# A change to a kernel

A Trainium2 kernel in Tile. Each change is traced through the code before it is run; then its result is given, and at the end why.

## The inputs

From the reference program:

~~~python
D_MODEL = 1024
BATCH = 1
SEQ = 512
DEPTH = 1
D_HEAD = 64
NSA_HEADS = 8
NSA_KV_HEADS = 2
NSA_GROUP = NSA_HEADS // NSA_KV_HEADS
D_NSA = NSA_HEADS * D_HEAD
D_KV = NSA_KV_HEADS * D_HEAD
N_BRANCH = 3
N_GATES = NSA_HEADS * N_BRANCH
CMP_BLOCK = 32
CMP_STRIDE = 16
CMP_HIDDEN = 256
SEL_BLOCK = 64
SEL_TOPK = 16
WINDOW = 512
Q_BLOCK = 64
GMLP_GROUPS = 8
GMLP_GROUP_DIM = 64
D_GMLP = GMLP_GROUPS * GMLP_GROUP_DIM
CHUNK = 128
D_MIX = D_NSA + D_GMLP
D_PROJ = D_NSA + 6 * D_KV + N_GATES + 2 * D_GMLP
SPLITS = (D_NSA, D_NSA + D_KV, D_NSA + 2 * D_KV, D_NSA + 3 * D_KV, D_NSA + 4 * D_KV, D_NSA + 5 * D_KV, D_NSA + 6 * D_KV, D_NSA + 6 * D_KV + N_GATES)
REL_BUCKETS = 32
REL_MAX_DIST = 128
D_FF = 2816
CONV_WIDTH = 3
EPS = 1e-6
NEG_INF = -1e30
FORCED_SCORE = 1e4
kernel_name = "hybrid_nsa_sgu_convffn_block"
_first_inputs = setup_inputs
_narrow_inputs = setup_inputs
~~~

The reference program's inputs, by name, type and shape:

~~~text
x: float32 [1, 512, 1024]
rel_bias: float32 [32, 8]
attn_norm: float32 [1, 1024]
w_in: float32 [1, 1024, 2328]
q_norm: float32 [1, 64]
k_norm_cmp: float32 [1, 64]
k_norm_slc: float32 [1, 64]
k_norm_win: float32 [1, 64]
cmp_pe_k: float32 [1, 32, 64]
cmp_w1_k: float32 [1, 2048, 256]
cmp_b1_k: float32 [1, 256]
cmp_w2_k: float32 [1, 256, 64]
cmp_pe_v: float32 [1, 32, 64]
cmp_w1_v: float32 [1, 2048, 256]
cmp_b1_v: float32 [1, 256]
cmp_w2_v: float32 [1, 256, 64]
sgu_norm: float32 [1, 512]
sgu_w: float32 [1, 8, 128, 128]
sgu_b: float32 [1, 8, 128]
w_out: float32 [1, 1024, 1024]
ffn_norm: float32 [1, 1024]
w_up: float32 [1, 1024, 5632]
conv_w: float32 [1, 3, 5632]
conv_b: float32 [1, 5632]
w_down: float32 [1, 2816, 1024]
~~~

## The kernel

This version passes the check below.

~~~python
import math
from contextlib import ExitStack
import numpy as np
import concourse.bass as bass
import concourse.tile as tile
from concourse import mybir
F32 = mybir.dt.float32
FR = mybir.dt.float32r
AF = mybir.ActivationFunctionType
OP = mybir.AluOpType
AX = mybir.AxisListType
T, D = 512, 1024
NT, KD = T // 128, D // 128
H, G, R, DH = 8, 2, 4, 64
FF = 2816
NF = FF // 128
EPS = 1e-6
NEG = -1e30
NB = (T - 32) // 16 + 1
CW = 528
GP, AS = 1, 1
BW = 656
SPLIT = {"q": (0, 512), "kc": (512, 128), "vc": (640, 128), "ks": (768, 128), "vs": (896, 128), "kw": (1024, 128),
         "vw": (1152, 128), "gl": (1280, 24), "u": (1304, 512), "v": (1816, 512)}
COLS = {}
_n = 0
for _name, _w in (("an", KD), ("fn", KD), ("qn", 1), ("kn", 3), ("b1", 4), ("pe", 32), ("sb", H), ("cv", 4 * 2 * NF)):
    COLS[_name] = (_n, _w)
    _n += _w
NCOLS = _n
CI, CM, CF = 0, 128, 256
NCONST = 256 + 2 * NB
def block_kernel(tc, xp, cols, consts, onehot, rel, sgn, sgw, win, w1, w2, wout, wup, wdn, outT):
    nc = tc.nc
    V, S, P, TE, LD = nc.vector, nc.scalar, nc.gpsimd, nc.tensor, nc.sync
    ctx = ExitStack()
    main = ctx.enter_context(tc.tile_pool(name="main", bufs=1))
    stream = ctx.enter_context(tc.tile_pool(name="stream", bufs=3))
    dram = ctx.enter_context(tc.tile_pool(name="dram", bufs=1, space=bass.MemoryType.DRAM))
    psum = ctx.enter_context(tc.tile_pool(name="psum", bufs=1, space=bass.MemoryType.PSUM))
    BANKS = {"acc": 2, "qk": 2, "tr": 2, "pv": 2}
    def bank(tag, shape=None):
        return psum.tile(shape or [128, 512], F32, name=tag, tag=tag, bufs=BANKS[tag])
    def f(ap):
        return ap.bitcast(F32)
    def split(hi, lo, src, eng=None):
        S.activation(hi, src, AF.Copy)
        (eng or V).tensor_tensor(lo, src, f(hi), OP.subtract)
    def split_scaled(hi, lo, src, scale):
        S.activation(hi, src, AF.Identity, scale=scale)
        V.scalar_tensor_tensor(lo, src, scale, f(hi), op0=OP.mult, op1=OP.subtract)
    def load_w(src, shape, eng=None):
        raw = stream.tile([128] + shape, F32, name="w_raw", tag="raw", bufs=3)
        LD.dma_start(raw, src)
        hi = stream.tile([128] + shape, FR, name="w_hi", tag="hi", bufs=3)
        lo = stream.tile([128] + shape, FR, name="w_lo", tag="lo", bufs=3)
        split(hi, lo, raw, eng)
        return hi, lo
    order = [(win["A"][p], [2, 512]) for p in range(1, 4)] + [(win["B"][p], [2, 256]) for p in range(4)]
    order += [(win["C"][p], [2, 280]) for p in range(4)]
    order += [(win["H"][c][p], [4, 256], P if c > 0 and GP else V) for c in range(5) for p in range(2)]
    order += [(wout[h][p], [4, 256], P if h and GP else V) for h in (1, 0) for p in range(4)]
    order += [(wup[j], [KD, 128]) for j in range(2 * NF)]
    order += [(wdn[h][p], [2, 512]) for h in range(2) for p in range(NF // 2)]
    ready = []
    def next_w(ahead=1):
        while len(ready) <= ahead and order:
            ready.append(load_w(*order.pop(0)))
        return ready.pop(0)
    def mm3(out, st, mv, first, last):
        TE.matmul(out, st[0], mv[0], start=first, stop=False)
        TE.matmul(out, st[0], mv[1], start=False, stop=False)
        TE.matmul(out, st[1], mv[0], start=False, stop=last)
    col = main.tile([128, NCOLS], F32, name="col")
    LD.dma_start(col, cols)
    def C(name, j=0, n=1):
        o = COLS[name][0]
        return col[:, o + j:o + j + n]
    cst = main.tile([128, NCONST], F32, name="cst")
    ident = cst[:, CI:CI + 128]
    half = main.tile([128, 16], F32, name="half")
    P.memset(half, -0.5)
    ones = main.tile([128, 2], F32, name="ones")
    P.memset(ones, 1.0)
    def rsqrt(dst, src, mean):
        n = src.shape[-1]
        p = src.shape[0]
        V.tensor_scalar(dst, src, mean, EPS, op0=OP.mult, op1=OP.add)
        P.tensor_tensor(dst, dst, half[:p, :n], OP.pow)
    att_s = ExitStack()
    att = att_s.enter_context(tc.tile_pool(name="att", bufs=1))
    ht = (main.tile([128, KD, T], FR, name="ht_hi", tag="a16"), main.tile([128, KD, T], FR, name="ht_lo", tag="b16"))
    QT = att.tile([128, H, T], FR, name="QT")
    KT = att.tile([128, 2, G, 2, T], FR, name="KT")
    KC = att.tile([128, G, 2, 32], FR, name="KC")
    VT = att.tile([128, NT, 2, G, 2, DH], FR, name="VT")
    VC = att.tile([32, G, 2, DH], FR, name="VC")
    bias = att.tile([128, H, CW], F32, name="bias")
    gates = att.tile([128, NT, 24], F32, name="gates")
    rstd = main.tile([128, NT], F32, name="rstd")
    qg = att.tile([128, 1], F32, name="qg")
    wbuf = att.tile([128, 2, 2, 4, 256], FR, name="wbuf", tag="oa")
    uvp_s = ExitStack()
    uvp = uvp_s.enter_context(tc.tile_pool(name="uvp", bufs=1))
    u_t = uvp.tile([128, NT, 512], F32, name="u_t")
    s1_s = ExitStack()
    s1 = s1_s.enter_context(tc.tile_pool(name="s1", bufs=1, side="right"))
    sc_s = ExitStack()
    sc = sc_s.enter_context(tc.tile_pool(name="sc", bufs=1))
    w = (stream.tile([128, 2, 512], FR, name="w_hi", tag="hi", bufs=3),
         stream.tile([128, 2, 512], FR, name="w_lo", tag="lo", bufs=3))
    ssq = s1.tile([128, T], F32, name="ssq")
    wA = [w]
    raw = stream.tile([128, 2, 512], F32, name="w_raw", tag="raw", bufs=3)
    for k in range(KD):
        xk = s1.tile([128, T], F32, name="xk", bufs=4)
        LD.dma_start(xk, xp[k])
        if k < 2:
            LD.dma_start(raw[:, k], win["A"][0][:, k])
            split(w[0][:, k], w[1][:, k], raw[:, k])
        elif k % 2 == 0:
            wA.append(next_w(0))
        split_scaled(ht[0][:, k, :], ht[1][:, k, :], xk, C("an", k))
        if k == 0:
            S.activation(ssq, xk, AF.Square)
        else:
            S.activation(xk, xk, AF.Square)
            V.tensor_tensor(ssq, ssq, xk, OP.add)
    LD.dma_start(cst, consts)
    def proj(n, acc, w=None, between=()):
        between = iter(between)
        for p in range(KD // 2):
            hi, lo = w[p] if w else next_w()
            for i in range(NT):
                for q in range(2):
                    k = 2 * p + q
                    s = slice(i * 128, (i + 1) * 128)
                    mm3(acc[i][:, :n], (ht[0][:, k, s], ht[1][:, k, s]), (hi[:, q, :], lo[:, q, :]),
                        k == 0, k == KD - 1)
            for _ in range(2):
                next(between, None)
    oh = s1.tile([33, BW], F32, name="oh")
    LD.dma_start(oh, onehot)
    rb = s1.tile([33, H], F32, name="rb")
    LD.dma_start(rb[:32], rel)
    P.memset(rb[32:33], NEG)
    accs = [bank("acc"), bank("acc"), bank("qk"), bank("qk")]
    proj(512, accs, wA)
    pss = bank("pv")
    for i in range(NT):
        TE.matmul(pss[:, i:i + 1], ssq[:, i * 128:(i + 1) * 128], ones[:, :1], start=True, stop=True)
    tmp = s1.tile([128, NT], F32, name="rs_t")
    V.tensor_copy(tmp, pss[:, :NT])
    rsqrt(rstd, tmp, 1.0 / D)
    V.tensor_scalar(qg, C("qn"), DH ** -0.5, None, op0=OP.mult)
    bsb = s1.tile([H, BW], F32, name="bsb")
    for o, n in ((0, 512), (512, BW - 512)):
        pb = bank("tr")
        TE.matmul(pb[:H, :n], rb, oh[:, o:o + n], start=True, stop=True)
        V.tensor_copy(bsb[:, o:o + n], pb[:H, :n])
    bd = dram.tile([H, 128, BW], F32, name="bd")
    LD.dma_start(bd, bsb[:, None, :].to_broadcast([H, 128, BW]))
    for h in range(H):
        LD.dma_start(bias[:, h], bass.AP(tensor=bd.tensor, offset=bd.offset + h * 128 * BW + 127,
                                         ap=[[BW - 1, 128], [1, CW]]))
    for i in range(NT):
        s = slice(i * 128, (i + 1) * 128)
        pr = s1.tile([128, 2, 2, G, DH], F32, name="prA", tag="t2k", bufs=3)
        S.activation(pr.rearrange("p a b g d -> p (a b g d)"), accs[i], AF.Copy, scale=rstd[:, i:i + 1])
        kk = pr[:, 0].rearrange("p b g d -> p (b g) d")
        sq = s1.tile([128, 4, DH], F32, name="ksq", tag="t1k", bufs=2)
        S.activation(sq, kk, AF.Square)
        ss = s1.tile([128, 4], F32, name="kss", bufs=2)
        V.tensor_reduce(ss, sq, AX.X, OP.add)
        rsqrt(ss, ss, 1.0 / DH)
        kn = s1.tile([128, 4, 2, DH], F32, name="kn", tag="t2k", bufs=3)
        pt = bank("tr")
        for j in range(4):
            V.tensor_scalar(kn[:, j], kk[:, j][:, None, :].to_broadcast([128, 2, DH]), ss[:, j:j + 1], None, op0=OP.mult)
            TE.transpose(pt[:, j * 128:(j + 1) * 128], kn[:, j].rearrange("p u d -> p (u d)"), ident)
        for br in range(2):
            t3 = pt[:, br * 256:br * 256 + 256].rearrange("p (g t) -> p g t", g=G)
            split_scaled(KT[:, br, :, 0, s], KT[:, br, :, 1, s], t3, C("kn", 1 + br))
        split(VT[:, i, :, :, 0], VT[:, i, :, :, 1], pr[:, 1])
    TTr = sc.tile([128, 2, 8, G, 32], F32, name="TTr")
    w2t = sc.tile([128, 2, 2, DH], F32, name="w2t")
    st32 = sc.tile([32, 2, G, DH], F32, name="st32")
    def compress(kv):
        tv = sc.tile([128, 16, G, NB], F32, name="tv")
        for hf in range(2):
            P.tensor_tensor(tv[:, hf * 8:hf * 8 + 8], TTr[:, kv, :, :, hf:hf + NB],
                            C("pe", 16 * kv + 8 * hf, 8)[:, :, None, None].to_broadcast([128, 8, G, NB]), OP.add)
        tt = sc.tile([128, 16, 2, G, NB], FR, name="tt", bufs=2)
        split(tt[:, :, 0], tt[:, :, 1], tv)
        yield
        ph = bank("pv")
        for c in range(4):
            raw = stream.tile([128, 4, 256], F32, name="w_raw", tag="raw", bufs=3)
            LD.dma_start(raw, w1[kv][c])
            hi, lo = wbuf[:, c % 2, 0], wbuf[:, c % 2, 1]
            split(hi, lo, raw)
            for q in range(4):
                s = 4 * c + q
                lh = tt[:, s].rearrange("p l g n -> p (l g n)")
                TE.matmul(ph[:4 * NB, :256], lh, hi[:, q, :], start=(s == 0), stop=False)
                TE.matmul(ph[:4 * NB, :256], lh, lo[:, q, :], start=False, stop=(s == 15))
            yield
        hs = sc.tile([4 * NB, 256], F32, name="hs", tag="hs")
        V.tensor_copy(hs, ph[:4 * NB, :256])
        pf = ph[:, 256:384]
        gh = sc.tile([128, 2, 2 * NB], F32, name="gh", tag="hs")
        for q in range(2):
            TE.matmul(pf[:, q * 64:q * 64 + 2 * NB], hs[:, q * 128:(q + 1) * 128], cst[:4 * NB, CF:CF + 2 * NB],
                      start=True, stop=True)
        for q in range(2):
            S.activation(gh[:, q], pf[:, q * 64:q * 64 + 2 * NB], AF.Gelu_apprx_tanh, bias=C("b1", 2 * kv + q))
        po = ph[:, 384:512]
        for g in range(G):
            for q in range(2):
                TE.matmul(po[:NB, g * DH:(g + 1) * DH], gh[:, q, g * NB:(g + 1) * NB], w2t[:, kv, q],
                          start=(q == 0), stop=(q == 1))
        V.tensor_copy(st32[:NB, kv], po[:NB, :128].rearrange("p (g d) -> p g d", g=G))
        if kv == 1:
            split(VC[:, :, 0], VC[:, :, 1], st32[:, 1])
            return
        ksq = sc.tile([32, G, DH], F32, name="kcsq", tag="hs")
        S.activation(ksq, st32[:, 0], AF.Square)
        kss = sc.tile([32, G], F32, name="kcss")
        V.tensor_reduce(kss, ksq, AX.X, OP.add)
        rsqrt(kss, kss, 1.0 / DH)
        kcn = sc.tile([32, G, 2, DH], F32, name="kcn", tag="hs")
        for g in range(G):
            V.tensor_scalar(kcn[:, g], st32[:, 0, g][:, None, :].to_broadcast([32, 2, DH]), kss[:, g:g + 1], None,
                            op0=OP.mult)
        pt = ph[:, 256:320]
        for g in range(G):
            TE.transpose(pt[:, g * 32:(g + 1) * 32], kcn[:, g].rearrange("p u d -> p (u d)"), ident[:32, :32])
        split_scaled(KC[:, :, 0], KC[:, :, 1], pt[:, :64].rearrange("p (g n) -> p g n", g=G), C("kn", 0))
    LD.dma_start(w2t, w2)
    P.memset(st32, 0.0)
    accs = [bank("acc"), bank("acc"), bank("qk"), bank("qk")]
    proj(256, accs)
    for i in range(NT):
        pr = s1.tile([128, 256], F32, name="prB", tag="t2k", bufs=3)
        S.activation(pr, accs[i][:, :256], AF.Copy, scale=rstd[:, i:i + 1])
        pt = bank("tr")
        for kv in range(2):
            TE.transpose(pt[:, kv * 128:(kv + 1) * 128], pr[:, kv * 128:(kv + 1) * 128], ident)
        for kv in range(2):
            src = pt[:, kv * 128:(kv + 1) * 128].rearrange("p (a s u) -> p u s a", s=8, u=2)
            for g in range(G):
                for u in range(2):
                    e = S.copy if u else V.tensor_copy
                    e(TTr[u * 64:(u + 1) * 64, kv, :, g, i * 8:(i + 1) * 8], src[g * 64:(g + 1) * 64, u])
    accs = [bank("acc"), bank("acc"), bank("qk"), bank("qk")]
    proj(280, accs)
    def q_prep(pool, i, g, acc):
        s = slice(i * 128, (i + 1) * 128)
        pr = pool.tile([128, R, DH], F32, name="prC", tag="t1k", bufs=4)
        S.activation(pr.rearrange("p h d -> p (h d)"), acc[:, :256], AF.Copy, scale=rstd[:, i:i + 1])
        sq = pool.tile([128, R, DH], F32, name="qsq", tag="t1k", bufs=4)
        S.activation(sq, pr, AF.Square)
        ss = pool.tile([128, R], F32, name="qss", bufs=2)
        V.tensor_reduce(ss, sq, AX.X, OP.add)
        rsqrt(ss, ss, 1.0 / DH)
        V.tensor_tensor(pr, pr, ss[:, :, None].to_broadcast([128, R, DH]), OP.mult)
        pt = acc[:, :256] if g else bank("tr")
        for j in range(2):
            TE.transpose(pt[:, j * 128:(j + 1) * 128], pr[:, 2 * j:2 * j + 2].rearrange("p h d -> p (h d)"), ident)
        p3 = pt[:, :256].rearrange("p (j t) -> p j t", j=2)
        for u in range(2):
            a, b = slice(u * 64, u * 64 + 64), slice((1 - u) * 64, (1 - u) * 64 + 64)
            hs = slice(g * R + u, g * R + R, 2)
            S.activation(QT[a, hs, s], p3[a], AF.Identity, scale=qg[a])
            V.scalar_tensor_tensor(QT[b, hs, s], p3[a], qg[a], f(QT[a, hs, s]), op0=OP.mult, op1=OP.subtract)
    def half_chunk():
        w = [next_w(), next_w()]
        for i in range(NT):
            s = slice(i * 128, (i + 1) * 128)
            acc = bank("acc")
            for k in range(KD):
                hi, lo = w[k // 4]
                mm3(acc[:, :256], (ht[0][:, k, s], ht[1][:, k, s]), (hi[:, k % 4], lo[:, k % 4]), k == 0, k == KD - 1)
            yield i, acc
    for i in range(NT):
        q_prep(sc, i, 0, accs[i])
        V.tensor_scalar(gates[:, i], accs[i][:, 256:280], rstd[:, i:i + 1], None, op0=OP.mult)
    V.tensor_scalar(gates, gates, -1.0, 80.0, op0=OP.mult, op1=OP.min)
    S.activation(gates, gates, AF.Exp)
    V.tensor_scalar(gates, gates, 1.0, None, op0=OP.add)
    V.reciprocal(gates, gates)
    V.memset(gates[:31, 0, :].rearrange("p (h b) -> p h b", b=3)[:, :, 0:1], 0.0)
    def u_chunk(c):
        for i, acc in half_chunk():
            S.activation(u_t[:, i, c * 256:(c + 1) * 256], acc[:, :256], AF.Copy, scale=rstd[:, i:i + 1])
            yield
    def q_chunk():
        for i, acc in half_chunk():
            q_prep(sc, i, 1, acc)
            yield
    qc = q_chunk()
    for kv in range(2):
        for n, _ in enumerate(compress(kv)):
            if n % 2 == 0:
                next(qc, None)
    for _ in qc:
        pass
    sc_s.close()
    s1_s.close()
    s2_s = ExitStack()
    s2 = s2_s.enter_context(tc.tile_pool(name="s2", bufs=1, side="right", reuse_waits="tile"))
    pl_s, pr_s = ExitStack(), ExitStack()
    big_p = pl_s.enter_context(tc.tile_pool(name="big_p", bufs=1, reuse_waits="tile"))
    small_p = pr_s.enter_context(tc.tile_pool(name="small_p", bufs=1, side="right", reuse_waits="tile"))
    oa = att.tile([128, 2, 4, T], FR, name="oa", tag="oa")
    o_a = (oa[:, 0], oa[:, 1])
    pvs = {}
    def scores(i, g, br):
        n = 8 * (i + 1)
        L = 128 * (i + 1)
        c0 = 384 - 128 * i
        qs = slice(i * 128, (i + 1) * 128)
        nm = s2.tile([128, R], F32, name="nm", bufs=3)
        sm = s2.tile([128, R], F32, name="sm", bufs=3)
        gv = gates[:, i, g * 12:(g + 1) * 12].rearrange("p (r b) -> p r b", b=3)[:, :, br]
        if br == 0:
            PC = s2.tile([128, R, 32], F32, name="PC", bufs=2)
            pc = bank("qk")[:, :R * 32].rearrange("p (r n) -> p r n", r=R)
            for r in range(R):
                for l in range(2):
                    TE.matmul(pc[:, r, :n], QT[:, g * R + r, qs], KC[:, g, l, :n], start=(l == 0), stop=(l == 1))
            cb = bias[:, g * R:(g + 1) * R, c0 + 31:c0 + 31 + 16 * (n - 1) + 1:16]
            V.tensor_tensor(PC[:, :, :n], pc[:, :, :n], cb, OP.add)
            V.tensor_reduce(nm, PC[:, :, :n], AX.X, OP.max)
            V.tensor_tensor(PC[:, :, :n], PC[:, :, :n], nm[:, :, None].to_broadcast([128, R, n]), OP.subtract)
            S.activation(PC[:, :, :n], PC[:, :, :n], AF.Exp)
            V.tensor_reduce(sm, PC[:, :, :n], AX.X, OP.add)
            V.reciprocal(sm, sm)
            V.tensor_tensor(sm, sm, gv, OP.mult)
            V.tensor_tensor(PC[:, :, :n], PC[:, :, :n], sm[:, :, None].to_broadcast([128, R, n]), OP.mult)
            return PC
        if i < 2:
            PP = small_p.tile([128, R, T // 2], F32, name="PPs", bufs=3)
        else:
            PP = big_p.tile([128, R, T], F32, name="PP", bufs=3)
        for r in range(R):
            h = g * R + r
            pq = bank("qk")
            for l in range(2):
                TE.matmul(pq[:, :L], QT[:, h, qs], KT[:, br - 1, g, l, :L], start=(l == 0), stop=(l == 1))
            V.tensor_tensor_reduce(PP[:, r, :L], pq[:, :L], bias[:, h, c0:c0 + L], -1.0, 3e38,
                                   OP.add, OP.min, nm[:, r:r + 1])
            S.activation(PP[:, r, :L], PP[:, r, :L], AF.Exp, bias=nm[:, r:r + 1], scale=-1.0, accum_out=sm[:, r:r + 1])
        V.reciprocal(sm, sm)
        V.tensor_tensor(sm, sm, gv, OP.mult)
        for r in range(R):
            if br == 2 and AS:
                S.activation(PP[:, r, :L], PP[:, r, :L], AF.Copy, scale=sm[:, r:r + 1])
            else:
                V.tensor_scalar(PP[:, r, :L], PP[:, r, :L], sm[:, r:r + 1], None, op0=OP.mult)
        return PP
    def mix(i, g, br, PP):
        n = 8 * (i + 1) if br == 0 else 128
        if br == 1:
            pvs[i, g] = bank("pv")
        pv = pvs[i, g]
        for s in range(i + 1 if br else 1):
            pt = bank("tr")
            for r in range(R):
                TE.transpose(pt[:n, r * 128:(r + 1) * 128], PP[:, r, s * 128:s * 128 + n], ident)
            th = s2.tile([128, 512], FR, name="th", bufs=2)
            tl = s2.tile([128, 512], FR, name="tl", bufs=2)
            split(th[:n], tl[:n], pt[:n])
            lh = (VT[:, s, br - 1, g] if br else VC[:n, g]).rearrange("p l d -> p (l d)")
            TE.matmul(pv, lh, th[:n], start=(br == 1 and s == 0), stop=False)
            TE.matmul(pv, lh, tl[:n], start=False, stop=(br == 0))
        if br:
            return
        qs = slice(i * 128, (i + 1) * 128)
        ot = s2.tile([64, 512], F32, name="ot", tag="sc2", bufs=2)
        S.activation(ot, pv[64:128], AF.Copy)
        of = s2.tile([128, 2, 128], F32, name="of", bufs=1)
        for u in range(2):
            V.tensor_tensor(of[u * 64:(u + 1) * 64], pv[:64].rearrange("p (k u t) -> p u k t", u=2, k=2)[:, u],
                            ot.rearrange("p (k u t) -> p u k t", u=2, k=2)[:, u], OP.add)
        split(o_a[0][:, 2 * g:2 * g + 2, qs], o_a[1][:, 2 * g:2 * g + 2, qs], of)
    x2_box = {}
    def w_out(src, tags):
        x2 = x2_box["x2"]
        for c in range(4):
            hi, lo = next_w()
            for q in range(2):
                n = 2 * c + q
                acc = bank(tags[n % len(tags)])
                s = slice(q * 128, (q + 1) * 128)
                for k in range(4):
                    mm3(acc, (hi[:, k, s], lo[:, k, s]), (src[0][:, k], src[1][:, k]), k == 0, k == 3)
                V.tensor_tensor(x2[:, n], acc, x2[:, n], OP.add)
                yield n
    def side_work():
        for c in range(2):
            yield from u_chunk(c)
        yield
        pr_s.close()
        pv_pool = s2_s.enter_context(tc.tile_pool(name="pv_pool", bufs=1, side="right", reuse_waits="tile"))
        v_t = pv_pool.tile([128, NT, 512], F32, name="v_t")
        for c in range(2):
            for i, acc in half_chunk():
                S.activation(v_t[:, i, c * 256:(c + 1) * 256], acc[:, :256], AF.Copy, scale=rstd[:, i:i + 1])
                yield
        sgnb = pv_pool.tile([128, 512], F32, name="sgnb")
        LD.dma_start(sgnb, bass.AP(tensor=sgn.tensor, offset=sgn.offset, ap=[[0, 128], [1, 512]]))
        wm = stream.tile([128, H, 128], F32, name="wm", tag="raw", bufs=3)
        LD.dma_start(wm, sgw)
        P.tensor_tensor(wm, wm, cst[:, CM:CM + 128][:, None, :].to_broadcast([128, H, 128]), OP.mult)
        S.activation(v_t, v_t, AF.Gelu_apprx_tanh)
        S.activation(u_t, u_t, AF.Gelu_apprx_tanh)
        vs = s2.tile([128, NT], F32, name="vs")
        for i in range(NT):
            sq = s2.tile([128, 512], F32, name="vsq", tag="sc2", bufs=2)
            S.activation(sq, v_t[:, i], AF.Square, accum_out=vs[:, i:i + 1])
        rsqrt(vs, vs, 1.0 / 512)
        for i in range(NT):
            V.scalar_tensor_tensor(v_t[:, i], v_t[:, i], vs[:, i:i + 1], sgnb, op0=OP.mult, op1=OP.mult)
        yield
        for g in range(8):
            pz = bank("acc")
            TE.matmul(pz[:, :256], wm[:, g], v_t[:, :, g * 64:(g + 1) * 64], start=True, stop=True)
            V.scalar_tensor_tensor(u_t[:, :, g * 64:(g + 1) * 64], pz[:, :256].rearrange("p (c e) -> p c e", c=NT),
                                   C("sb", g), u_t[:, :, g * 64:(g + 1) * 64], op0=OP.add, op1=OP.mult)
        os = main.tile([128, 2, 4, T], FR, name="os", tag="b16")
        for k in range(4):
            pt = bank("acc")
            for i in range(NT):
                TE.transpose(pt[:, i * 128:(i + 1) * 128], u_t[:, i, k * 128:(k + 1) * 128], ident)
            split(os[:, 0, k], os[:, 1, k], pt)
        yield
        x2_box["x2"] = main.tile([128, KD, T], F32, name="x2", tag="a16")
        LD.dma_start(x2_box["x2"], xp.rearrange("k p t -> p k t"))
        for _ in w_out((os[:, 0], os[:, 1]), ("acc",)):
            yield
    steps = [(0, 0, 1), (0, 0, 2), (1, 0, 1), (1, 0, 2), (0, 0, 0), (1, 0, 0)]
    steps += [(i, g, br) for i, g in ((0, 1), (1, 1), (2, 0), (2, 1), (3, 0), (3, 1)) for br in (1, 2, 0)]
    plan = [0, 1, 1, 1, 1, 1] + [1, 1, 0] + [1, 1, 1] + [2, 1, 1] + [2, 2, 1] + [2, 2, 1] + [2, 2, 0]
    side = side_work()
    prev = None
    for st, cnt in zip(steps, plan):
        cur = scores(*st)
        if prev:
            mix(*prev)
        prev = (*st, cur)
        for _ in range(cnt):
            next(side, None)
    mix(*prev)
    for _ in side:
        pass
    x2 = x2_box["x2"]
    s2_s.close()
    pl_s.close()
    uvp_s.close()
    hp = ctx.enter_context(tc.tile_pool(name="hp", bufs=1, side="right"))
    h2 = (hp.tile([128, KD, T], FR, name="h2_hi"), hp.tile([128, KD, T], FR, name="h2_lo"))
    RB = hp.tile([128, T], F32, name="RB")
    ssum = hp.tile([128, T], F32, name="ssum")
    sqn = hp.tile([128, T], F32, name="sqn")
    for n in w_out(o_a, ("acc", "qk")):
        split_scaled(h2[0][:, n], h2[1][:, n], x2[:, n], C("fn", n))
        if n == 0:
            P.tensor_tensor(ssum, x2[:, n], x2[:, n], OP.mult)
        else:
            P.tensor_tensor(sqn, x2[:, n], x2[:, n], OP.mult)
            P.tensor_tensor(ssum, ssum, sqn, OP.add)
    att_s.close()
    s3 = ctx.enter_context(tc.tile_pool(name="s3", bufs=1))
    gA = main.tile([128, 8, T], FR, name="gA", tag="b16")
    gB = s3.tile([128, NF - 8, T], FR, name="gB")
    gL = s3.tile([128, NF, T], FR, name="gL")
    gt = ([gA[:, j] if j < 8 else gB[:, j - 8] for j in range(NF)], [gL[:, j] for j in range(NF)])
    def row_scale():
        r2 = s3.tile([128, NT], F32, name="r2")
        pr2 = bank("tr")
        for i in range(NT):
            TE.matmul(pr2[:, i:i + 1], ssum[:, i * 128:(i + 1) * 128], ones[:, :1], start=True, stop=True)
        V.tensor_copy(r2, pr2[:, :NT])
        rsqrt(r2, r2, 1.0 / D)
        prb = bank("tr")
        for i in range(NT):
            TE.matmul(prb[:, i * 128:(i + 1) * 128], r2[:, i:i + 1].to_broadcast([128, 128]), ident, start=True, stop=True)
        S.activation(RB, prb, AF.Copy)
    upt = [[s3.tile([128, T + 2], F32, name=f"up{w}{b}") for b in range(2)] for w in range(2)]
    for w in range(2):
        for b in range(2):
            P.memset(upt[w][b][:, :2], 0.0)
    def up_mm(j, w):
        hi, lo = next_w()
        acc = bank(("acc", "qk")[w])
        for k in range(KD):
            mm3(acc, (hi[:, k], lo[:, k]), (h2[0][:, k], h2[1][:, k]), k == 0, k == KD - 1)
        return acc
    for j in range(NF):
        pa = [up_mm(j, 0), up_mm(j, 1)]
        if j == 0:
            row_scale()
        cv = []
        for w in range(2):
            u = upt[w][j % 2]
            V.tensor_tensor(u[:, 2:], pa[w], RB, OP.mult)
            c = s3.tile([128, T], F32, name=f"cv{w}", bufs=1)
            n = w * NF + j
            S.activation(c, u[:, 2:], AF.Identity, bias=C("cv", 4 * n + 3), scale=C("cv", 4 * n + 2))
            V.scalar_tensor_tensor(c, u[:, 1:T + 1], C("cv", 4 * n + 1), c, op0=OP.mult, op1=OP.add)
            V.scalar_tensor_tensor(c, u[:, :T], C("cv", 4 * n), c, op0=OP.mult, op1=OP.add)
            cv.append(c)
        S.activation(cv[1], cv[1], AF.Silu)
        V.tensor_tensor(cv[0], cv[0], cv[1], OP.mult)
        split(gt[0][j], gt[1][j], cv[0])
    for nh in range(2):
        acc = [bank(t) for t in (("tr", "tr", "pv", "pv"), ("acc", "acc", "qk", "qk"))[nh]]
        for p in range(NF // 2):
            hi, lo = next_w()
            for n in range(4):
                for q in range(2):
                    k = 2 * p + q
                    s = slice(n * 128, (n + 1) * 128)
                    mm3(acc[n], (hi[:, q, s], lo[:, q, s]), (gt[0][k], gt[1][k]), k == 0, k == NF - 1)
        for n in range(4):
            m = nh * 4 + n
            V.tensor_tensor(x2[:, m], acc[n], x2[:, m], OP.add)
            LD.dma_start(outT[m], x2[:, m])
    ctx.close()
def bucket(dist):
    d = np.maximum(dist, 1).astype(np.float32)
    lb = 16 + (np.log(d / np.float32(16)) / np.float32(math.log(128 / 16)) * np.float32(16)).astype(np.int32)
    return np.where(dist < 16, np.maximum(dist, 0), np.clip(lb, 16, 31))
def kernel(**inputs):
    import concourse.bacc as bacc
    from concourse.bass_utils import run_bass_kernel_spmd as run
    a = {k: np.asarray(v) for k, v in inputs.items()}
    c = np.ascontiguousarray
    def colz(v):
        return v.reshape(-1, 128).T
    def dup(v):
        return np.concatenate([v, v])[:, None]
    xp = c(a["x"][0].T.reshape(KD, 128, T))
    cv = np.stack([a["conv_w"][0][0], a["conv_w"][0][1], a["conv_w"][0][2], a["conv_b"][0]], -1)
    cv = cv.reshape(2 * NF, 128, 4).transpose(1, 0, 2).reshape(128, -1)
    pe = [a[n][0].reshape(16, 128).T for n in ("cmp_pe_k", "cmp_pe_v")]
    cols = c(np.concatenate(
        [colz(a["attn_norm"][0]), colz(a["ffn_norm"][0]), dup(a["q_norm"][0]),
         dup(a["k_norm_cmp"][0]), dup(a["k_norm_slc"][0]), dup(a["k_norm_win"][0]),
         colz(a["cmp_b1_k"][0]), colz(a["cmp_b1_v"][0]), pe[0], pe[1], a["sgu_b"][0].T, cv], axis=1))
    consts = np.zeros((128, NCONST), np.float32)
    consts[:, :128] = np.eye(128)
    consts[:, 128:256] = np.triu(np.ones((128, 128)))
    consts[:2 * NB, 256:] = np.eye(2 * NB)
    consts[2 * NB:4 * NB, 256:] = np.eye(2 * NB)
    y = np.arange(BW)
    dist = 511 - y
    onehot = np.zeros((33, BW), np.float32)
    onehot[np.where(dist < 0, 32, bucket(dist)), y] = 1.0
    w_in = a["w_in"][0]
    def pick(names):
        return np.concatenate([w_in[:, SPLIT[n][0]:SPLIT[n][0] + SPLIT[n][1]] for n in names], axis=1)
    def pairs(w):
        return w.reshape(KD // 2, 2, 128, -1).transpose(0, 2, 1, 3)
    q0 = np.concatenate([w_in[:, :256], pick(["gl"])], axis=1)
    rest = np.concatenate([w_in[:, 256:512], pick(["u", "v"])], axis=1)
    win = {"A": c(pairs(pick(["ks", "kw", "vs", "vw"]))), "B": c(pairs(pick(["kc", "vc"]))), "C": c(pairs(q0)),
           "H": c(rest.reshape(2, 4, 128, 5, 256).transpose(3, 0, 2, 1, 4))}
    w1 = c(np.stack([a["cmp_w1_k"][0], a["cmp_w1_v"][0]]).reshape(2, 4, 4, 128, 256).transpose(0, 1, 3, 2, 4))
    w2 = c(np.stack([a["cmp_w2_k"][0], a["cmp_w2_v"][0]]).reshape(2, 2, 128, 64).transpose(2, 0, 1, 3))
    wout = c(a["w_out"][0].reshape(2, 4, 128, 4, 256).transpose(0, 3, 2, 1, 4))
    wup = c(a["w_up"][0].reshape(KD, 128, 2, NF, 128).transpose(3, 2, 1, 0, 4).reshape(2 * NF, 128, KD, 128))
    wdn = c(a["w_down"][0].reshape(NF // 2, 2, 128, 2, 512).transpose(3, 0, 2, 1, 4))
    arrays = {"xp": xp, "cols": cols, "consts": consts, "onehot": onehot, "rel": c(a["rel_bias"]),
              "sgn": c(a["sgu_norm"][0]), "sgw": c(a["sgu_w"][0].transpose(2, 0, 1)),
              "w1": w1, "w2": w2, "wout": wout, "wup": wup, "wdn": wdn}
    arrays.update({"win" + n: w for n, w in win.items()})
    nc = bacc.Bacc("TRN2", target_bir_lowering=False, num_devices=1)
    h = {n: nc.dram_tensor(n, v.shape, F32, kind="ExternalInput").ap() for n, v in arrays.items()}
    out = nc.dram_tensor("outT", (KD, 128, T), F32, kind="ExternalOutput").ap()
    with tile.TileContext(nc, schedule_with_timeline_sim=True) as tc:
        block_kernel(tc, h["xp"], h["cols"], h["consts"], h["onehot"], h["rel"], h["sgn"], h["sgw"],
                     {n: h["win" + n] for n in win}, h["w1"], h["w2"], h["wout"], h["wup"], h["wdn"], out)
    r = run(nc, [arrays], core_ids=[0])
    return c(np.asarray(r.results[0]["outT"]).reshape(D, T).T)[None]
~~~

## The check

Each version is built for the chip and then run in the instruction-level simulator with its race detector on. The run must end, and the outputs must be finite and agree with the reference within bounds. A version can fail by a data race, a semaphore race, a deadlock, NaN or inf, wrong values, a read of memory that it has not written, or a refusal by the build. The simulator fills memory that was never written with NaN and refuses most reads of bytes that still belong to an earlier tile. Tile gives a tile its slot at its first write; tiles of one tag take their slots in the order in which the code first writes them, while other ready work may be reordered; a deadlock over slots is found when the kernel is built. The race detector takes semaphore waits and drains, with what follows from them, as order. Queue order serves between TensorE's matmuls and transposes, except in the row-tile case below; on another engine it does not order a compute instruction's write after an earlier compute instruction's read, whatever the distance. It also counts as data races, when nothing orders them, two engines on one PSUM bank and 32-partition quadrant, reads included; two matmuls from different row tiles of one tiling mode into one bank and quadrant; and two Pool instructions in which different Q7 cores both read or both write the same 16 partitions, the cores being counted from each operand's start partition. A wait on an engine's compute instruction covers its earlier compute instructions. Most reads of SBUF or PSUM bytes last written under another tensor's name are refused, padding included.

## Change 1, to the kernel above

~~~diff
--- before.py
+++ after.py
@@ -18,7 +18,9 @@
 NEG = -1e30
 NB = (T - 32) // 16 + 1
 CW = 528
-GP, AS = 1, 1
+EP = [3, 3, 4, 4]
+SP = [1, 1] + [1, 1, 0] + [1, 1, 1] + [2, 1, 1] + [2, 2, 1] + [2, 2, 1] + [2, 2, 0]
+GP, AS, T1K, PPB = 1, 1, 4, 2
 BW = 656
 SPLIT = {"q": (0, 512), "kc": (512, 128), "vc": (640, 128), "ks": (768, 128), "vs": (896, 128), "kw": (1024, 128),
          "vw": (1152, 128), "gl": (1280, 24), "u": (1304, 512), "v": (1816, 512)}
@@ -56,9 +58,8 @@
         lo = stream.tile([128] + shape, FR, name="w_lo", tag="lo", bufs=3)
         split(hi, lo, raw, eng)
         return hi, lo
-    order = [(win["A"][p], [2, 512]) for p in range(1, 4)] + [(win["B"][p], [2, 256]) for p in range(4)]
-    order += [(win["C"][p], [2, 280]) for p in range(4)]
-    order += [(win["H"][c][p], [4, 256], P if c > 0 and GP else V) for c in range(5) for p in range(2)]
+    order = [(win["A"][p], [2, 512]) for p in range(1, 4)] + [(win["C"][p], [2, 280]) for p in range(4)]
+    order += [(win["H"][c][p], [4, 256], P if c > 1 and GP else V) for c in range(6) for p in range(2)]
     order += [(wout[h][p], [4, 256], P if h and GP else V) for h in (1, 0) for p in range(4)]
     order += [(wup[j], [KD, 128]) for j in range(2 * NF)]
     order += [(wdn[h][p], [2, 512]) for h in range(2) for p in range(NF // 2)]
@@ -193,7 +194,7 @@
         tt = sc.tile([128, 16, 2, G, NB], FR, name="tt", bufs=2)
         split(tt[:, :, 0], tt[:, :, 1], tv)
         yield
-        ph = bank("pv")
+        ph = bank("acc")
         for c in range(4):
             raw = stream.tile([128, 4, 256], F32, name="w_raw", tag="raw", bufs=3)
             LD.dma_start(raw, w1[kv][c])
@@ -239,32 +240,18 @@
     LD.dma_start(w2t, w2)
     P.memset(st32, 0.0)
     accs = [bank("acc"), bank("acc"), bank("qk"), bank("qk")]
-    proj(256, accs)
-    for i in range(NT):
-        pr = s1.tile([128, 256], F32, name="prB", tag="t2k", bufs=3)
-        S.activation(pr, accs[i][:, :256], AF.Copy, scale=rstd[:, i:i + 1])
-        pt = bank("tr")
-        for kv in range(2):
-            TE.transpose(pt[:, kv * 128:(kv + 1) * 128], pr[:, kv * 128:(kv + 1) * 128], ident)
-        for kv in range(2):
-            src = pt[:, kv * 128:(kv + 1) * 128].rearrange("p (a s u) -> p u s a", s=8, u=2)
-            for g in range(G):
-                for u in range(2):
-                    e = S.copy if u else V.tensor_copy
-                    e(TTr[u * 64:(u + 1) * 64, kv, :, g, i * 8:(i + 1) * 8], src[g * 64:(g + 1) * 64, u])
-    accs = [bank("acc"), bank("acc"), bank("qk"), bank("qk")]
     proj(280, accs)
     def q_prep(pool, i, g, acc):
         s = slice(i * 128, (i + 1) * 128)
-        pr = pool.tile([128, R, DH], F32, name="prC", tag="t1k", bufs=4)
+        pr = pool.tile([128, R, DH], F32, name="prC", tag="t1k", bufs=T1K)
         S.activation(pr.rearrange("p h d -> p (h d)"), acc[:, :256], AF.Copy, scale=rstd[:, i:i + 1])
-        sq = pool.tile([128, R, DH], F32, name="qsq", tag="t1k", bufs=4)
+        sq = pool.tile([128, R, DH], F32, name="qsq", tag="t1k", bufs=T1K)
         S.activation(sq, pr, AF.Square)
         ss = pool.tile([128, R], F32, name="qss", bufs=2)
         V.tensor_reduce(ss, sq, AX.X, OP.add)
         rsqrt(ss, ss, 1.0 / DH)
         V.tensor_tensor(pr, pr, ss[:, :, None].to_broadcast([128, R, DH]), OP.mult)
-        pt = acc[:, :256] if g else bank("tr")
+        pt = bank("tr")
         for j in range(2):
             TE.transpose(pt[:, j * 128:(j + 1) * 128], pr[:, 2 * j:2 * j + 2].rearrange("p h d -> p (h d)"), ident)
         p3 = pt[:, :256].rearrange("p (j t) -> p j t", j=2)
@@ -298,19 +285,24 @@
         for i, acc in half_chunk():
             q_prep(sc, i, 1, acc)
             yield
-    qc = q_chunk()
-    for kv in range(2):
-        for n, _ in enumerate(compress(kv)):
-            if n % 2 == 0:
-                next(qc, None)
-    for _ in qc:
-        pass
-    sc_s.close()
+    def kv_chunk():
+        for i, acc in half_chunk():
+            pr = sc.tile([128, 256], F32, name="prB", tag="t1k", bufs=T1K)
+            S.activation(pr, acc[:, :256], AF.Copy, scale=rstd[:, i:i + 1])
+            pt = bank("tr")
+            for kv in range(2):
+                TE.transpose(pt[:, kv * 128:(kv + 1) * 128], pr[:, kv * 128:(kv + 1) * 128], ident)
+            for kv in range(2):
+                src = pt[:, kv * 128:(kv + 1) * 128].rearrange("p (a s u) -> p u s a", s=8, u=2)
+                for g in range(G):
+                    for u in range(2):
+                        e = S.copy if u else V.tensor_copy
+                        e(TTr[u * 64:(u + 1) * 64, kv, :, g, i * 8:(i + 1) * 8], src[g * 64:(g + 1) * 64, u])
+            yield
     s1_s.close()
     s2_s = ExitStack()
     s2 = s2_s.enter_context(tc.tile_pool(name="s2", bufs=1, side="right", reuse_waits="tile"))
     pl_s, pr_s = ExitStack(), ExitStack()
-    big_p = pl_s.enter_context(tc.tile_pool(name="big_p", bufs=1, reuse_waits="tile"))
     small_p = pr_s.enter_context(tc.tile_pool(name="small_p", bufs=1, side="right", reuse_waits="tile"))
     oa = att.tile([128, 2, 4, T], FR, name="oa", tag="oa")
     o_a = (oa[:, 0], oa[:, 1])
@@ -340,7 +332,7 @@
             V.tensor_tensor(PC[:, :, :n], PC[:, :, :n], sm[:, :, None].to_broadcast([128, R, n]), OP.mult)
             return PC
         if i < 2:
-            PP = small_p.tile([128, R, T // 2], F32, name="PPs", bufs=3)
+            PP = small_p.tile([128, R, T // 2], F32, name="PPs", bufs=PPB)
         else:
             PP = big_p.tile([128, R, T], F32, name="PP", bufs=3)
         for r in range(R):
@@ -397,6 +389,11 @@
                     mm3(acc, (hi[:, k, s], lo[:, k, s]), (src[0][:, k], src[1][:, k]), k == 0, k == 3)
                 V.tensor_tensor(x2[:, n], acc, x2[:, n], OP.add)
                 yield n
+    def early_work():
+        yield from q_chunk()
+        yield from kv_chunk()
+        for kv in range(2):
+            yield from compress(kv)
     def side_work():
         for c in range(2):
             yield from u_chunk(c)
@@ -439,11 +436,25 @@
         LD.dma_start(x2_box["x2"], xp.rearrange("k p t -> p k t"))
         for _ in w_out((os[:, 0], os[:, 1]), ("acc",)):
             yield
-    steps = [(0, 0, 1), (0, 0, 2), (1, 0, 1), (1, 0, 2), (0, 0, 0), (1, 0, 0)]
+    steps = [(0, 0, 1), (0, 0, 2), (1, 0, 1), (1, 0, 2)]
+    plan = EP
+    early = early_work()
+    prev = None
+    for st, cnt in zip(steps, plan):
+        cur = scores(*st)
+        if prev:
+            mix(*prev)
+        prev = (*st, cur)
+        for _ in range(cnt):
+            next(early, None)
+    for _ in early:
+        pass
+    sc_s.close()
+    big_p = pl_s.enter_context(tc.tile_pool(name="big_p", bufs=1, reuse_waits="tile"))
+    steps = [(0, 0, 0), (1, 0, 0)]
     steps += [(i, g, br) for i, g in ((0, 1), (1, 1), (2, 0), (2, 1), (3, 0), (3, 1)) for br in (1, 2, 0)]
-    plan = [0, 1, 1, 1, 1, 1] + [1, 1, 0] + [1, 1, 1] + [2, 1, 1] + [2, 2, 1] + [2, 2, 1] + [2, 2, 0]
+    plan = SP
     side = side_work()
-    prev = None
     for st, cnt in zip(steps, plan):
         cur = scores(*st)
         if prev:
@@ -564,9 +575,9 @@
     def pairs(w):
         return w.reshape(KD // 2, 2, 128, -1).transpose(0, 2, 1, 3)
     q0 = np.concatenate([w_in[:, :256], pick(["gl"])], axis=1)
-    rest = np.concatenate([w_in[:, 256:512], pick(["u", "v"])], axis=1)
-    win = {"A": c(pairs(pick(["ks", "kw", "vs", "vw"]))), "B": c(pairs(pick(["kc", "vc"]))), "C": c(pairs(q0)),
-           "H": c(rest.reshape(2, 4, 128, 5, 256).transpose(3, 0, 2, 1, 4))}
+    rest = np.concatenate([w_in[:, 256:512], pick(["kc", "vc", "u", "v"])], axis=1)
+    win = {"A": c(pairs(pick(["ks", "kw", "vs", "vw"]))), "C": c(pairs(q0)),
+           "H": c(rest.reshape(2, 4, 128, 6, 256).transpose(3, 0, 2, 1, 4))}
     w1 = c(np.stack([a["cmp_w1_k"][0], a["cmp_w1_v"][0]]).reshape(2, 4, 4, 128, 256).transpose(0, 1, 3, 2, 4))
     w2 = c(np.stack([a["cmp_w2_k"][0], a["cmp_w2_v"][0]]).reshape(2, 2, 128, 64).transpose(2, 0, 1, 3))
     wout = c(a["w_out"][0].reshape(2, 4, 128, 4, 256).transpose(0, 3, 2, 1, 4))
~~~

### Trace

1. The diff, in order.
   - Constants `EP`, `SP`, `T1K=4`, `PPB=2` replace the inline plan and buffer counts.
   - `order` loses `win["B"]`; `win["H"]` goes from 5 to 6 chunks, with Pool used for `c > 1`.
   - `compress` takes `ph` from tag `acc` instead of `pv`.
   - The `proj(256, accs)` block goes; its body becomes `kv_chunk`, with `prB` in `sc` tag `t1k`.
   - `q_prep` always takes `pt` from tag `tr`.
   - `s1_s` closes before `sc_s`; `s2` and `small_p` open while `sc` lives; `big_p` opens later.
   - `PPs` has 2 buffers.
   - `early_work` runs q_chunk, kv_chunk and both compressions between and after the first four score steps; the remaining steps follow `SP`.
   - On the host, `rest` gains kc and vc.

2. Does the weight stream still line up? `rest` is 256+128+128+512+512 = 1536 columns = 6·256, so `reshape(2, 4, 128, 6, 256)` holds. Chunk 0 is the second half of q, 1 is kc|vc, 2–3 are u, 4–5 are v. Consumption: `next_w(0)` at k = 2, 4, 6 takes A1–A3; `proj(280)` takes four C; then q_chunk, kv_chunk, two u_chunks and two v passes take two pieces each, 12 in all, then `wout`. Each consumer gets its own columns. `half_chunk` holds two hi/lo pairs plus one prefetched, which is three of three slots, and the pairs of the chunk before have had their last read by then.

3. Do the plans cover the steps? `EP` has 4 entries for 4 steps. `SP` has 2+6·3 = 20 for 2+18 steps, so `zip` cuts nothing. Early yields: 4 (q) + 4 (kv) + 2·(1+4) = 18. `EP` advances 14, and `for _ in early: pass` runs the rest, the final `KC` and `VC` writes included. `scores(0,0,0)`, the first reader of `KC`, is written after that.

4. Do the first four score steps read anything not yet made? They have g = 0 and br 1 or 2. `QT[:, 0:4]` comes from `q_prep(sc, i, 0, accs[i])`, `KT` and `VT` from the A loop, `bias` from the DRAM loads and `gates` from the reciprocal; all are written above. `big_p` is unassigned then, but i is 0 or 1 and the code takes `small_p`. Heads 4–7 are first read at (0,1,1), after q_chunk.

5. Is `TTr` whole before `compress`? `kv_chunk` writes columns `i * 8:(i + 1) * 8` for i = 0..3, which is 0..31, for both kv, g and u. `tv` reads `hf:hf + 31`, at most column 31. The generator finishes before `compress(0)` begins. `prB` is [128, 256] fp32, 1024 bytes, equal to `prC`. `st32` and `w2t` are filled before `proj(280)`.

6. Can PSUM tags lock up? `acc`: q_chunk and kv_chunk take one bank per i, finished with before the next. `ph` of `compress(0)` then holds one across its yields, and the score steps between use only `qk`, `tr` and `pv`. `compress(1)` follows, and u_chunk starts after the drain. `pv`: (0,0) and (1,0) hold both banks from their br 1 to their br 0. Had `ph` stayed on `pv`, a third holder would have been waiting; moving it to `acc` removes that. `pvs[0,1]` is written in the step after (0,1,1), when `mix(0,0,0)` is already done. `tr`: every `pt` is read out within its own call.

7. Does an accumulation group break? The group in `pv` starts with `start=(br == 1 and s == 0)` and stays open across early work, but its bank is its own. The Trainium skill's PSUM page says a starting matmul clears bits only over its own bank and quadrants, so `ph` in another bank cannot touch it. Inside `ph`, the later `start=True` groups at columns 256 and up begin after `stop=(s == 15)`.

8. Are two `PPs` slots enough? scores(0,0,1) takes slot 0 and scores(0,0,2) slot 1; `mix(0,0,1)` reads slot 0; scores(1,0,1) takes slot 0; `mix(0,0,2)` frees slot 1. Never more than two live. The last small tile is (1,1,2), mixed in step (1,1,0). Cumulative side advances are 7 there, 9 at (2,0,1), 10 at (2,0,2); `pr_s.close()` runs on the tenth, after that use.

9. Do `wbuf` and `oa` conflict? Both have tag `oa`, one slot, 16,384 bytes. The new order calls `att.tile(... name="oa")` before `wbuf` is written. Slots are given at first write: `wbuf` in `compress`, `oa` in `mix(0,0,0)`, after all of `wbuf`'s readers in code order. The call alone claims nothing, and no cycle forms.

10. Pool nesting and space. `sc` and `uvp` are on the left, `s1`, `s2`, `small_p` on the right. Closing `s1` before `sc` is out of opening order, but the passing version already closes `s2` before the later-opened `big_p`, so each side stacks separately. Nothing after `s1_s.close()` names `s1`.
   Bytes, small tiles rounded to 32: main 35,136; stream 36,864; att 76,192; uvp 8,192; together 156,384. `sc`: 4,096+1,024+1,024+3,968+15,872+1,024+32+4,096+64 = 31,200. `s2`: 96+96+1,024+8,192+4,096+1,024+32 = 14,560. `small_p`: 8,192. Sum 210,336. The Trainium skill's SBUF page gives about 208 KiB, leaving about 2,500. The earlier phase with `s1` (23,808) is 211,392, already met by the passing kernel. Later, `big_p` 24,576 with `s2` and `pv_pool` 10,240 gives 205,760.

11. Pool engine and operands: the moved splits on Pool read SBUF `raw` and `hi` from partition 0, so each Q7 core stays on its own partitions. `kv_chunk` copies from PSUM on ScalarE and VectorE, both allowed; Tile orders the pair on one bank.

12. Weighing. No step left a fault open. The riskiest new access is the write of `oa` over `wbuf`, with its `tile()` call now early; it is closed by first-write slot assignment and by `for _ in early: pass`. Next is the margin of about 2,500 bytes, which `PPB` = 2 keeps positive. The forecast is a clean run.

Verdict before the run: it passes the check (chance of passing: 84 in 100).

### Result

The version passed the check.

## Why change 1 passed

A near version deadlocked:

~~~text
DeadlockException: Deadlock detected!
Tile x2_2604 (needed by I-2605, InstDMACopy from kernel.py::436) is waiting for a slot of tag 'a16' of pool 'main' (bufs=1); all of that tag's slots are held by ht_hi_76.
Tile pv_1206 (needed by I-1211, InstMatmult from kernel.py::206) is waiting for a slot of tag 'pv' (without tag= or offset=, a tile's tag is its name) of pool 'psum' (bufs=2); all of that tag's slots are held by pv_1116, pv_811.
Tile th_1525 (needed by I-1527, InstActivation from kernel.py::49) is waiting for a slot of tag 'th' (without tag= or offset=, a tile's tag is its name) of pool 's2' (bufs=2); all of that tag's slots are held by th_1378, th_1451.
[cut]
~~~

From that version to this one:

~~~diff
--- before.py
+++ after.py
@@ -195,5 +195,5 @@
         split(tt[:, :, 0], tt[:, :, 1], tv)
         yield
-        ph = bank("pv")
+        ph = bank("acc")
         for c in range(4):
             raw = stream.tile([128, 4, 256], F32, name="w_raw", tag="raw", bufs=3)
~~~

The easiest place to break was the `pv` tag, which has two banks. `mix` takes one with `pvs[i, g] = bank("pv")` at br 1 and finishes with it at br 0. After the early steps, (0,0) and (1,0) hold both. Their br 0 mixes need `VC`, which `compress(1)` writes only at its end. Here `ph = bank("acc")` keeps `compress` off that tag, and the four early steps take only `qk`, `tr` and `pv`.

The near version differs only in `ph = bank("pv")`. Its message has `pv_1206`, needed by matmul I-1211, waiting while `pv_1116` and `pv_811` hold the tag. By the order of the code they are likely the `ph` of `compress(1)`, `pvs[1, 0]` and `pvs[0, 0]`. `ph` waits for a `mix` that waits for `VC`, which waits for `ph`. The waits for `th_1525` and `x2_2604` are likely consequences.

The deciding rule, from the check and the message: a tile waits for a slot of its tag, and a cycle is found at build. In the earlier kernel `compress` ran wholly before the first `mix`, so `pv` was free for it.

On a chip. No chip run of this version is shown, and a pass in the simulator leaves that open.

The trace in hindsight. The forecast was right. Step 6 decided it: it put both `pv` banks with (0,0) and (1,0), and said that with `ph` on `pv` "a third holder would have been waiting", which the near version's message bears out. Step 3 is false on one harmless point: the fourteenth advance of `EP` already runs the end of `compress(0)`, so `KC` is written there, and `for _ in early: pass` writes only `VC`. Recounted and agreeing: 18 early yields against 14 advances, the tenth side advance at (2,0,2), and 210,336 bytes with about 2,500 left. The result settles the open doubts on that margin, on `s1` closing before `sc`, and on the early `tile()` call for `oa`. Step 12 ranked `oa` over `wbuf` as the riskiest access; the near version shows that the tag of `ph` was a real point of failure.

To carry over. When work is moved between steps that hold PSUM slots across iterations, count the live holders of each tag at every new interleaving. Check that no waiting tile produces what a holder needs before it can be released.
